# A change to a kernel

A Trainium2 kernel in raw Bass. Each change is traced through the code before it is run; then its result is given, and at the end why.

## The inputs

From the reference program:

~~~python
D_MODEL = 1024
BATCH = 1
SEQ = 256
DEPTH = 2
DEC_BATCH = 8
DEC_SEQ = 1
PAST_LEN = 256
PAGE_SIZE = 128
NSA_HEADS = 8
NSA_GROUPS = 2
NSA_HPG = NSA_HEADS // NSA_GROUPS
HEAD_DIM = 64
SCALE = HEAD_DIM ** -0.5
CMP_LEN = 32
CMP_STRIDE = 16
CMP_HID = 2 * HEAD_DIM
SEL_LEN = 64
N_SEL = 16
WINDOW = 512
Q_BLOCK = 128
GLA_HEADS = 4
GLA_DK = D_MODEL // 4 // GLA_HEADS
GLA_DV = D_MODEL // 2 // GLA_HEADS
GLA_RANK = 16
GLA_TAU = 16.0
GLA_CHUNK = 64
D_FF = 4 * D_MODEL
N_KV_SLOTS = 4
ROPE_THETA = 10000.0
EPS = 1e-5
BIG = 1e6
DN_ALPHA = (2.0 * DEPTH) ** 0.25
DN_BETA = (8.0 * DEPTH) ** -0.25
SPLIT_SIZES = (NSA_HEADS * HEAD_DIM, 6 * NSA_GROUPS * HEAD_DIM, 3 * NSA_HEADS,
               GLA_HEADS * GLA_DK, GLA_HEADS * GLA_DK, GLA_HEADS * GLA_DV,
               GLA_RANK, GLA_HEADS * GLA_DV, 2 * D_MODEL)
SPLIT_POINTS = tuple(int(v) for v in np.cumsum(SPLIT_SIZES)[:-1])
D_IN = sum(SPLIT_SIZES)
kernel_name = 'nsa_gla_parallel_deepnorm_decode_step'
~~~

The reference program's inputs, by name, type and shape:

~~~text
x_prompt: float32 [1, 256, 1024]
x_sample: float32 [8, 1, 1024]
cache_nsa_kv: float32 [20, 2, 128, 4, 2, 64]
cache_win_kv: float32 [8, 2, 256, 2, 2, 64]
state_gla: float32 [8, 2, 4, 64, 128]
page_table: int32 [8, 2]
ln_in_g: float32 [1024]
ln_in_b: float32 [1024]
w_in: float32 [2, 1024, 4904]
cmp_k_pe: float32 [2, 32, 64]
cmp_k_w1: float32 [2, 2048, 128]
cmp_k_w2: float32 [2, 128, 64]
cmp_v_pe: float32 [2, 32, 64]
cmp_v_w1: float32 [2, 2048, 128]
cmp_v_w2: float32 [2, 128, 64]
gla_w_a2: float32 [2, 16, 256]
gla_b_a: float32 [2, 256]
gla_norm_g: float32 [2, 128]
w_nsa_up: float32 [2, 512, 1024]
w_gla_up: float32 [2, 512, 1024]
w_out: float32 [2, 1024, 1024]
ln1_g: float32 [2, 1024]
ln1_b: float32 [2, 1024]
mlp_w1: float32 [2, 1024, 4096]
mlp_w2: float32 [2, 4096, 1024]
ln2_g: float32 [2, 1024]
ln2_b: float32 [2, 1024]
~~~

## The kernel

This version passes the check below. Parts that the changes do not touch are left out, as marked.

~~~python
from contextlib import ExitStack
import concourse.bass as bass
from concourse import mybir
F32 = mybir.dt.float32
F32R = mybir.dt.float32r
I32 = mybir.dt.int32
ALU = mybir.AluOpType
ACT = mybir.ActivationFunctionType
AX = mybir.AxisListType.X
D = 1024
KD = D // 128
SEQ, NS = 256, 8
NT = SEQ + NS
LAYERS = 2
HEADS, GROUPS, HD = 8, 2, 64
# ... lines 16 to 18 left out
NWIN = 15
# ... lines 20 to 33 left out
C_ID, C_ONE, C_ROT, C_CAUS, C_TRI, C_MID, C_AFT, C_GM = (128 * i for i in range(8))
C_COS = 1024
C_SIN = C_COS + NT
C_CADD = C_SIN + NT
# ... lines 38 to 40 left out
C_EPS = C_KD + 8
C_N = C_EPS + 1
V_L1G, V_L1B, V_L2G, V_L2B, V_GN, V_PEK, V_PEV, V_N = 0, 8, 16, 24, 32, 33, 49, 65
class Banks:
    def __init__(self, plan, ready, done, banks):
        self.plan, self.ready, self.done, self.banks = plan, ready, done, banks
        self.total = len(plan)
        self.at = {name: i for i, name in enumerate(plan)}
# ... lines 49 to 59 left out
        self.sem, self.per = sem, per_layer
    def at(self, l, n):
        return l * self.per + n
# ... lines 63 to 66 left out
def build(nc, A, O):
    RING = 4
    TILES = 61
    T_Q, T_KV, T_GLA, T_GR, T_CMP, T_MG, T_UP, T_OUT, T_M1, T_M2 = 0, 2, 5, 9, 11, 13, 21, 25, 29, 45
# ... lines 71 to 96 left out
    with ExitStack() as ctx:
        def sb(name, shape, dt=F32):
            return ctx.enter_context(nc.sbuf_tensor(name, shape, dt))
        def pb(name):
            return ctx.enter_context(nc.psum_tensor(name, [128, 512], F32))
        def sem(name):
            return ctx.enter_context(nc.semaphore(name))
# ... lines 104 to 113 left out
        mgT = sb("mgT", [128, 16, NT])
# ... lines 115 to 137 left out
        ident, ones = cst[:, C_ID:C_ID + 128], cst[:, C_ONE:C_ONE + 128]
        epsc = cst[:, C_EPS:C_EPS + 1]
        ptab = sb("ptab", [1, 16], I32)
        hT = sb("hT", [128, KD, NT])
# ... lines 142 to 164 left out
        sq = mgT[:, 8:16, :]
# ... lines 166 to 182 left out
        lv = sb("lv", [128, V_N])
# ... lines 184 to 203 left out
        Qflat = sb("Qz", [128, 2 * NS * 64 + 72])
        Qz = Qflat[:, 0:2 * NS * 64].rearrange("p (r s x) -> p r s x", r=2, s=NS)
        C64 = sb("C64", [64, NWIN])
        s64 = sb("s64", [64, 12])
        PTflat = sb("PTs", [128, 4 * 64 + 24])
        PTs = PTflat[:, 0:256].rearrange("p (n r) -> p n r", n=4)
        so_sb = PTflat[:, 0:256].rearrange("p (a n) -> p a n", a=2)
        PTcs = sb("PTcs", [NWIN, 64 + 24])
        An = sb("An", [64, 2, 8])
        Pnflat = sb("Pn", [8, 2 * 64 + 24])
        Pn = Pnflat[:, 0:128].rearrange("p (r n) -> p r n", r=2)
        xla = sb("xla", [128, 3, 256])
        lla = tmp(768).rearrange("p (g n) -> p g n", g=3)
        ela = sb("ela", [128, 2, 8])
        wprod = pflat[:, 768:1024].rearrange("p (b n) -> p b n", b=2)
        wsum = [xla[:, j, :].rearrange("p (b n) -> p b n", b=2) for j in range(2)]
        qsflat = sb("qsz", [128, 2 * NS * 2 + 32])
# ... lines 221 to 226 left out
        rr = tmp(512)
        go_sb = tmp(512)
        kz = go_sb[0:NS, :].rearrange("p (s n) -> p s n", s=2)
# ... lines 230 to 235 stand in the diff
        sc = Banks(sc_plan, sem("sc_ready"), sem("sc_done"), [pb("sc0"), pb("sc1")])
        ob = Banks(o_plan, sem("o_ready"), sem("o_done"), [pb("o0"), pb("o1")])
        w_landed = [sem(f"w_landed{i}") for i in range(RING)]
        m2_part = Steps(sem("m2_part"), 12)
        const_in, tables_in = sem("const_in"), sem("tables_in")
        x_in = sem("x_in")
# ... lines 242 to 246 left out
        mixers_done = Steps(sem("mixers_done"), 1)
        val_in = Steps(sem("val_in"), 16 * NS)
        val_copied = Steps(sem("val_copied"), NS)
# ... lines 250 to 256 stand in the diff
        dve_link.per, act_link.per = DVE_LINKS, ACT_LINKS
        h_ready = Steps(sem("h_ready"), 16)
        h_hi_d, h_lo_d = Steps(sem("h_hi_d"), 8), Steps(sem("h_lo_d"), 8)
# ... lines 260 to 312 left out
        TG = [(0, 128), (128, 128), (256, NS)]
# ... lines 314 to 329 left out
        def _(sp):
# ... lines 331 to 337 left out
            for l in range(LAYERS):
# ... lines 339 to 356 left out
                def cached(s):
# ... lines 358 to 360 left out
                    for pg in range(2):
                        page = sp.value_load(ptab[0:1, 2 * s + pg:2 * s + pg + 1], min_val=0, max_val=A["cache_nsa_kv"].shape[0] - 1)
                        src = A["cache_nsa_kv"][bass.ds(page, 1), bass.ds(l, 1)].rearrange("a b (i r) j g d -> (a b i) r (j g d)", r=2)
# ... lines 364 to 373 left out
                def cmp_w1(i):
                    dst = wt[slot_of(l, T_CMP + i)][:, :].rearrange("p (k n) -> p k n", k=16)
                    src = wl(("cmp_k_w1", "cmp_v_w1")[i]).rearrange("(k p) n -> p k n", p=128)
# ... lines 377 to 379 left out
                sp.wait_ge(acc.ready, acc.filled(l, "kv5"))
# ... lines 381 to 404 left out
        parts_of = {**{T_Q + i: 4 for i in range(2)}, **{T_CMP + i: 2 for i in range(2)}, **{T_UP + i: 3 for i in range(4)}}
        def landed(l, t):
            return w_landed[slot_of(l, t)], sum(16 * parts_of.get(x % TILES, 1) for x in range(l * TILES + t + 1)
                                                if x % RING == slot_of(l, t))
        @block.gpsimd
        def _(pool):
            pool.memset(vecr[:, :], 0.0).then_inc(ini["zero"], 1)
            pool.wait_ge(ini["zero"], 1)
            pool.dma_start(vecr[0:8, :], A["ln_in_g"].rearrange("(c p) -> c p", p=128)).then_inc(lnv_in, 16)
            pool.dma_start(vecr[8:16, :], A["ln_in_b"].rearrange("(c p) -> c p", p=128)).then_inc(lnv_in, 16)
            pool.memset(small[:, :], 1.0).then_inc(ini["zero"], 1)
            pool.memset(Qz[:, :, :, :], 0.0).then_inc(ini["zero"], 1)
            pool.memset(wsm[:, :, :], 0.0).then_inc(ini["zero"], 1)
            pool.memset(qsflat[:, :], 0.0).then_inc(ini["zero"], 1)
            pool.memset(PTflat[:, 256:280], 0.0).then_inc(ini["zero"], 1)
            pool.memset(PTcs[:, 64:88], 0.0).then_inc(ini["zero"], 1)
            pool.memset(Pnflat[:, 128:152], 0.0).then_inc(ini["zero"], 1)
# ... lines 422 to 428 stand in the diff
                wv = A["w_in"][bass.ds(l, 1)].rearrange("a (k p) n -> p (a k) n", p=128)
                pool.wait_ge(mixers_done.sem, mixers_done.at(l, 1))
                pool.dma_start(wsm[:, :, 0:RANK], wv[:, :, OFF_LR:OFF_LR + RANK]).then_inc(wsm_in.sem, 16)
# ... lines 432 to 458 left out
                for j in range(2):
                    pool.wait_ge(*landed(l, T_CMP + j))
                    w = wt[slot_of(l, T_CMP + j)][:, :].rearrange("p (m b n) -> p m b n", m=8, b=2)
                    for m in range(8):
                        col = lv[:, V_PEK + 16 * j + 2 * m:V_PEK + 16 * j + 2 * m + 2][:, :, None].to_broadcast([128, 2, 128])
# ... lines 464 to 466 left out
                        if m > 0:
                            pool.wait_ge(pe_sum.sem, pe_sum.at(l, 15 * j + 2 * m))
                            nc.gpsimd.tensor_tensor(wsum[j], wsum[j], wprod, ALU.add).then_inc(pe_sum.sem, 1)
# ... lines 470 to 482 left out
                def chunk_sums(i, res):
                    for c in range(1, KD):
                        for n, (dst, src, sem_, v) in enumerate(((sumx, hT, res.sem, res.at(l, c + 1)), (sumq, sq, ln_sq.sem, ln_sq.at(l, 8 * i + c + 1)))):
                            pool.wait_ge(sem_, v)
                            if c > 1:
                                pool.wait_ge(ln_sum.sem, ln_sum.at(l, 14 * i + 2 * c - 3 + n))
# ... lines 489 to 495 stand in the diff
        @block.tensor
        def _(pe):
            mm = nc.tensor.matmul
            pe.wait_ge(const_in, 16)
# ... lines 500 to 521 stand in the diff
                    pe.wait_ge(sem_, value)
                def take(bk, name):
                    wait(bk.done, bk.free(l, name))
                    return bk.bank(name)
                def chunk(name, w, n, mv, k0=0, kn=KD, free=True, first=True, last=True, m=128):
                    bank = acc.bank(name)
                    if free:
                        pe.wait_ge(acc.done, acc.free(l, name))
                    for k in range(kn):
                        ins = mm(bank[0:m, 0:NT], w(k, n), mv(k), start=(first and k == 0), stop=(last and k == kn - 1))
                    if last:
                        ins.then_inc(acc.ready, 1)
# ... lines 534 to 543 left out
                def split_chunk(name, w, n, hi, lo, k0=0, kn=KD, first=True, last=True):
                    bank = acc.bank(name)
                    if first:
                        wait(acc.done, acc.free(l, name))
# ... lines 548 to 551 left out
                    if last:
                        ins.then_inc(acc.ready, 1)
                    return ins
                def split_pair(names, w, hi, lo, wait_k):
                    banks = [take(acc, name) for name in names]
                    for k in range(KD):
                        wait_k(k)
                        for n in range(2):
# ... lines 560 to 563 left out
                            if k == KD - 1:
                                ins.then_inc(acc.ready, 1)
                def gate_chunk(e):
                    name, n = gate_name(e), e % 2
                    hi, lo = gate_hi(e), wlo[slot_of(l, gate_tile(e))]
                    wait(gate_lo_d.sem, gate_lo_d.at(l, e + 1))
                    split_chunk(name, ((lambda k, _: hi[:, k, :]), (lambda k, _: lo[:, k, 128 * n:128 * n + 128])), n,
                                lambda k: x_hi[:, k, :], lambda k: x_lo[:, k, :])
# ... lines 572 to 585 left out
                def rotate(i):
                    src, name = (qT[:, i, :], f"q{i}") if i < 4 else (kvT[:, 2 * (i - 3), :], f"kv{2 * (i - 3)}")
# ... lines 588 to 590 left out
                def rows_tr(i):
# ... lines 592 to 594 left out
                    c0, n = TG[i // 2]
# ... lines 596 to 615 left out
                for s in range(NS):
# ... lines 617 to 622 left out
                    for n in range(4):
                        src = stg[s % 3][:, n, 256:384] if n < 2 else stw[:, s % 3, n - 2, :]
# ... lines 625 to 638 left out
                for i in range(6):
                    c0, n = TG[i // 2]
# ... lines 641 to 708 left out
                def values(p):
# ... lines 710 to 715 left out
                    for br in range(2):
                        for kb in range(t + 1):
                            for g in range(2):
                                c0 = (3 + 2 * br) * 128 + 64 * g
# ... lines 720 to 740 left out
                def sample_values():
# ... lines 742 to 745 left out
                    for a in range(2):
                        quads = [(4 * a + j, b[32 * j:32 * j + 32, 128 * a:128 * a + 128]) for j in range(4)]
                        for br in range(2):
                            c0 = (3 + 2 * br) * 128
# ... lines 750 to 804 left out
                def gla_values(t):
# ... lines 806 to 812 left out
                    for ch in range(2):
# ... lines 814 to 817 left out
                        for h2 in range(2):
                            for hp in range(2):
                                c0 = 128 * hp + 64 * ch
# ... lines 821 to 823 left out
                            if ch == 1:
                                ins.then_inc(ob.ready, 1)
                def sample_update(i):
                    wait(kz_d.sem, kz_d.at(l, i + 1))
                    b = take(tb, f"SU{i}")
                    for a in range(2):
                        for hp in range(2):
                            for h2 in range(2):
                                h, c0 = 2 * hp + h2, 256 * a + 128 * hp
                                ins = mm(b[64 * h2:64 * h2 + 64, c0:c0 + 128], kz[:, a, 64 * h:64 * h + 64],
                                         gltok[0:NS, 2, 256 + 128 * h:384 + 128 * h], start=True, stop=True)
                    ins.then_inc(tb.ready, 1)
                def sample_output():
                    wait(qs_d.sem, qs_d.at(l, 1))
                    wait(tb.done, tb.emptied(l, "SU3"))
                    b = take(ob, "gos")
                    for a in range(2):
                        for hp in range(2):
                            c0 = 256 * a + 128 * hp
                            for j in range(4):
                                s = 4 * a + j
                                ins = mm(b[32 * j:32 * j + 32, c0:c0 + 128], qsflat[:, 2 * (NS * hp + s):2 * (NS * hp + s) + 32], Sst[:, s, hp, :], start=True, stop=True)
                    ins.then_inc(ob.ready, 1)
                def sample_output_tr():
                    wait(ob.done, ob.emptied(l, "gos"))
                    b = take(tb, "gost")
                    for n in range(4):
                        ins = tr(b[:, 128 * n:128 * n + 128], go_sb[:, 128 * n:128 * n + 128], 0, 128)
                    ins.then_inc(tb.ready, 1)
                for k in range(9):
# ... lines 854 to 856 left out
                        compressed_tr(1)
                    if k >= 1:
                        prob_tr(2 * k - 2)
# ... lines 860 to 867 stand in the diff
                        log_decays()
                        compressed_tr(0)
                    elif k == 1:
# ... lines 871 to 892 left out
                        sample_output_tr()
                    elif k == 8:
                        head_squares(1)
# ... lines 896 to 901 stand in the diff
                w = tile_in(T_UP)
                for n in range(2):
                    chunk(f"up{2 * n}", w, n, lambda k: onT[:, k, :], kn=4)
# ... lines 905 to 911 left out
                def norm_sums(i):
                    for n, (name, src) in enumerate((("m", sumx), ("v", sumq))):
                        b = take(sc, f"ln{i + 1}{name}")
                        wait(ln_sum.sem, ln_sum.at(l, 14 * i + 13 + n))
                        mm(b[:, 0:NT], ones, src, start=True, stop=True).then_inc(sc.ready, 1)
# ... lines 917 to 933 left out
                for cg in range(4):
                    for kg in range(4):
# ... lines 936 to 938 left out
                        for n in range(2):
                            ins = split_chunk(f"m2_{2 * cg + n}", w, n, lambda k: hid_hi[:, 8 * kg + k, :], lambda k: hid_lo[:, 8 * kg + k, :],
                                              first=(kg == 0), last=(kg == 3))
                        if kg < 3:
                            ins.then_inc(m2_part.sem, 1)
                norm_sums(1)
            pe.wait_ge(h_ready.sem, LAYERS * 16 + 8)
            for n in range(6):
# ... lines 947 to 953 stand in the diff
        @block.scalar
# ... lines 955 to 963 stand in the diff
                        act.wait_ge(*tile_used(l - 1, TILES - 2 + t))
                    elif t == SPLIT_B + 1:
                        act.wait_ge(acc.ready, acc.filled(l, "mg15"))
                    elif T_Q + 2 <= t < SPLIT_A or t > SPLIT_B + 1:
                        act.wait_ge(*tile_used(l, t - 2))
                    act.wait_ge(*landed(l, t))
                for a in halves:
                    A_(whi[hi_buf(t)][:, 4 * a:4 * a + 4, :],
                       wt[slot_of(l, t)][:, 1024 * a:1024 * a + 1024].rearrange("p (k n) -> p k n", k=4), ACT.Copy).then_inc(w_hi.sem, 1)
# ... lines 973 to 995 stand in the diff
                    links[0] += 1
                    ins.then_inc(act_link.sem, 1)
                    act.wait_ge(act_link.sem, act_link.at(l, links[0]))
                def evac(name, dst, func=ACT.Copy, m=128, **kw):
                    act.wait_ge(acc.ready, acc.filled(l, name))
                    A_(dst, acc.bank(name)[0:m, 0:NT], func, **kw).then_inc(acc.done, 1)
                def split_gate_hi(e):
# ... lines 1003 to 1006 left out
                    A_(gate_hi(e), wt[slot_of(l, t)][:, :].rearrange("p (k n) -> p k n", k=KD)[:, :, 128 * n:128 * n + 128], ACT.Copy).then_inc(gate_hi_d.sem, 1)
                split_hi(l, T_Q + 2)
                chunks = ([(f"q{i}", qT[:, i, :]) for i in range(4)] + [(f"kv{i}", kvT[:, i, :]) for i in range(6)])
                for i, (name, dst) in enumerate(chunks):
                    evac(name, dst)
                    if i % 2 == 1 and 3 <= i // 2 + 2 < SPLIT_A:
                        split_hi(l, i // 2 + 2)
# ... lines 1014 to 1017 left out
                act.wait_ge(ini["zero"], 10)
                act.wait_ge(acc.ready, acc.filled(l, "small"))
                link(A_(small[0:RANK, :], acc.bank("small")[0:RANK, 0:NT], ACT.Copy))
                A_(gateT[:, :], acc.bank("small")[32:56, 0:NT], ACT.Copy).then_inc(acc.done, 1)
# ... lines 1022 to 1024 left out
                for s in range(NS):
                    act.wait_ge(cache_in[s % 3].sem, cache_in[s % 3].at(l, 48 * (s // 3 + 1)))
                    A_(Vs[:, 0, s, :, :], stg[s % 3][:, :, 384:512], ACT.Copy).then_inc(val_copied.sem, 1)
                    if s < 4:
                        evac(f"gla{4 + s}", glT[:, 4 + s, :])
                    else:
                        i = s - 4
                        act.wait_ge(acc.ready, acc.filled(l, f"gr{i}"))
                        link(A_(gre[:, i, :], acc.bank(f"gr{i}")[:, 0:NT], ACT.Exp, scale=-1.0))
                        A_(grT[:, i, :], acc.bank(f"gr{i}")[:, 0:NT], ACT.Copy).then_inc(acc.done, 1)
# ... lines 1035 to 1038 left out
                for br in range(2):
                    A_(P64[:, br, :], sc.bank(f"ssc{br}")[0:64, 0:NKEY], ACT.Exp, scale=SCALE, bias=s64[:, 3 + br:4 + br],
                       accum_out=s64[:, 6 + br:7 + br]).then_inc(sc.done, 1)
                act.wait_ge(acc.done, acc.emptied(l, "gr3"))
                link(A_(gre, gre, ACT.Ln, bias=1.0))
                A_(gre, gre, ACT.Exp, scale=-1.0).then_inc(gre_sig.sem, 1)
                act.wait_ge(tb.done, tb.emptied(l, "gate"))
                A_(gates[:, :, :], gates[:, :, :], ACT.Exp, scale=-1.0).then_inc(gate_exp.sem, 1)
                split_gate_hi(13)
                for j, name in enumerate(("hidk", "hidv")):
# ... lines 1049 to 1051 left out
                    A_(hx[:, j, :], b[:, 0:270], ACT.Identity, bias=hb[:, j:j + 1]).then_inc(sc.done, 1)
                    act.wait_ge(hid_u.sem, hid_u.at(l, j + 1))
                    A_(hy, hy, ACT.Exp, scale=-2.0 * GELU_C).then_inc(hid_e.sem, 1)
                def gate_sigmoid(i):
                    m = mgT[:, i, :]
                    evac(f"mg{i}", m, ACT.Exp, scale=-1.0)
                    act.wait_ge(acc.done, acc.emptied(l, f"mg{i}"))
                    link(A_(m, m, ACT.Ln, bias=1.0))
                    A_(m, m, ACT.Exp, scale=-1.0).then_inc(mg_sig.sem, 1)
# ... lines 1061 to 1072 left out
                A_(C64[:, :], sc.bank("ssc2")[0:64, 0:NWIN], ACT.Exp, scale=SCALE, bias=s64[:, 5:6],
                   accum_out=s64[:, 8:9]).then_inc(sc.done, 1)
                def unit_exp(u):
# ... lines 1076 to 1080 left out
                    A_(PS[:, u % 2, 0, 0:n], b[:, 0:n], ACT.Exp, scale=SCALE, bias=st[:, u % 2, 2:3],
                       accum_out=st[:, u % 2, 4:5]).then_inc(u_half.sem, 1)
                    A_(PS[:, u % 2, 1, 0:n], b[:, 256:256 + n], ACT.Exp, scale=SCALE, bias=st[:, u % 2, 3:4],
                       accum_out=st[:, u % 2, 5:6]).then_inc(sc.done, 1)
                def sample_values():
                    act.wait_ge(ob.ready, ob.filled(l, "so"))
                    A_(so_sb, ob.bank("so")[:, 0:256].rearrange("p (a n) -> p a n", a=2), ACT.Copy).then_inc(ob.done, 1)
                def sample_outputs():
                    act.wait_ge(ob.ready, ob.filled(l, "gos"))
                    A_(go_sb, ob.bank("gos")[:, :], ACT.Copy).then_inc(ob.done, 1)
                def log_decays():
# ... lines 1092 to 1094 left out
                    A_(lla[:, :, :], lla[:, :, :], ACT.Ln, bias=1.0).then_inc(la_e.sem, 1)
                def decays(t):
# ... lines 1097 to 1103 left out
                    A_(EB[:, 2, :, :], B[:, :, 1, :], ACT.Exp, scale=-1.0).then_inc(sc.done, 1)
                def decays_after(t):
                    act.wait_ge(tb.done, tb.emptied(l, f"aft{t}"))
                    A_(kd, kd, ACT.Exp).then_inc(g_ea.sem, 1)
                def rms_squares(i):
                    n = 512 if i < 2 else 32
                    c0, m = TG[i]
                    if i > 0:
                        act.wait_ge(sc.ready, sc.filled(l, f"rms{i - 1}"))
                    if i == 2:
                        act.wait_ge(tb.done, tb.emptied(l, "gost"))
                        A_(osq[:, 0:n].rearrange("p (h s) -> p h s", h=4), ogT[:, :, c0:c0 + m], ACT.Square).then_inc(r_sq.sem, 1)
                        return
                    for h2 in range(2):
                        name = f"go{i}{h2}"
                        act.wait_ge(ob.ready, ob.filled(l, name))
                        o = ob.bank(name)[:, 0:n // 2].rearrange("p (h t) -> p h t", h=2)
                        ins = A_(osq[:, 0:n].rearrange("p (h t) -> p h t", h=4)[:, h2:4:2, :], o, ACT.Square)
# ... lines 1122 to 1125 left out
                        A_(ogT[:, h2:4:2, c0:c0 + m], o, ACT.Copy).then_inc(ob.done, 1)
                def rms_scale(i):
# ... lines 1128 to 1131 left out
                    A_(rr[:, 0:n], sc.bank(f"rms{i}")[:, 0:n], ACT.Ln, scale=1.0 / DV, bias=epsc).then_inc(sc.done, 1)
                    act.wait_ge(sc.done, sc.emptied(l, f"rms{i}"))
                    A_(rr[:, 0:n], rr[:, 0:n], ACT.Exp, scale=-0.5).then_inc(r_rs.sem, 1)
                def pair_out(p):
                    act.wait_ge(ob.ready, ob.filled(l, f"o{p}"))
                    A_(onT[:, p % 4, 128 * (p // 4):128 * (p // 4) + 128], ob.bank(f"o{p}")[:, 0:128], ACT.Copy).then_inc(ob.done, 1)
                for k in range(9):
                    if k < 8:
                        unit_exp(2 * k)
# ... lines 1141 to 1148 stand in the diff
                        log_decays()
                    elif k == 1:
                        act.wait_ge(tb.done, tb.emptied(l, "elas"))
                        A_(ela[:, :, :], ela[:, :, :], ACT.Exp, scale=1.0 / TAU).then_inc(ela_d.sem, 1)
# ... lines 1153 to 1165 left out
                    elif k == 8:
                        rms_scale(1)
                        rms_squares(2)
# ... lines 1169 to 1174 stand in the diff
                act.wait_ge(ob.done, ob.emptied(l, "o7"))
                act.wait_ge(tb.done, tb.emptied(l, "sot"))
                A_(u_hi[:, 0:4, :], onT[:, :, :], ACT.Copy).then_inc(u_hi_d.sem, 1)
                split_hi(l, T_UP + 1)
                act.wait_ge(og_d.sem, og_d.at(l, 3))
                A_(u_hi[:, 4:8, :], ogT, ACT.Copy).then_inc(u_hi_d.sem, 1)
                def merged_hi(i):
                    act.wait_ge(up_m.sem, up_m.at(l, i + 1))
                    A_(m_hi[:, i, :], mgT[:, i, :], ACT.Copy).then_inc(m_hi_d.sem, 1)
                for i in range(16):
# ... lines 1185 to 1189 left out
                    if i >= 3 and i % 2 == 1:
                        split_hi(l, T_UP + (i - 3) // 4 + 2, ((i - 3) // 2 % 2,))
                merged_hi(7)
                split_hi(l, T_UP + 5, (1,))
                def square(i, res, c):
                    act.wait_ge(res.sem, res.at(l, c + 1))
                    A_(sq[:, c, :], hT[:, c, :], ACT.Square).then_inc(ln_sq.sem, 1)
                def norm(i, vb):
                    act.wait_ge(sc.ready, sc.filled(l, f"ln{i + 1}m"))
                    A_(mu, sc.bank(f"ln{i + 1}m")[:, 0:NT], ACT.Copy, scale=1.0 / D).then_inc(sc.done, 1)
                    act.wait_ge(sc.ready, sc.filled(l, f"ln{i + 1}v"))
                    A_(rs, sc.bank(f"ln{i + 1}v")[:, 0:NT], ACT.Copy, scale=1.0 / D).then_inc(sc.done, 1)
                    act.wait_ge(ln_var.sem, ln_var.at(l, i + 1))
                    link(A_(rs, rs, ACT.Ln, bias=epsc))
                    A_(rs, rs, ACT.Exp, scale=-0.5).then_inc(ln_rs.sem, 1)
                    for c in range(KD):
                        act.wait_ge(ln_sc.sem, ln_sc.at(l, 8 * i + c + 1))
                        A_(hT[:, c, :], hT[:, c, :], ACT.Identity, bias=lv[:, vb + c:vb + c + 1]).then_inc(h_ready.sem, 1)
                        if i == 0:
                            act.wait_ge(h_ready.sem, h_ready.at(l, 9 + c))
                            A_(h_hi[:, c, :], hT[:, c, :], ACT.Copy).then_inc(h_hi_d.sem, 1)
# ... lines 1211 to 1221 left out
                split_hi(l, T_M1 + 1)
                norm(0, V_L1B)
                for i in range(32):
# ... lines 1225 to 1227 left out
                    act.wait_ge(acc.done, acc.emptied(l, f"m1_{i}"))
                    A_(hid_hi[:, i, :], yb[:, i % 2, :], ACT.Square).then_inc(hid_hi_d.sem, 1)
                    if i % 2 == 1:
                        split_hi(l, T_M1 + i // 2 + 2)
                act.wait_ge(hid_lo_d.sem, hid_lo_d.at(l, 32))
                for t in range(16):
# ... lines 1234 to 1240 left out
                    if t < 14:
                        split_hi(l, T_M2 + t + 2)
                    elif l + 1 < LAYERS:
                        split_hi(l + 1, t - 14)
                norm(1, V_L2B)
                assert links[0] == act_link.per, links[0]
# ... lines 1247 to 1269 stand in the diff
                    V.tensor_tensor(wlo[slot_of(l, t)][:, 4 * a:4 * a + 4, :], wt[slot_of(l, t)][:, 1024 * a:1024 * a + 1024].rearrange("p (k n) -> p k n", k=4),
                                    whi[hi_buf(t)][:, 4 * a:4 * a + 4, :], ALU.subtract).then_inc(w_lo.sem, 1)
# ... lines 1272 to 1295 stand in the diff
                    links[0] += 1
                    ins.then_inc(dve_link.sem, 1)
                    dve.wait_ge(dve_link.sem, dve_link.at(l, links[0]))
# ... lines 1299 to 1301 left out
                def split_gate_lo(e):
# ... lines 1303 to 1305 left out
                    V.tensor_tensor(wlo[slot_of(l, t)][:, :, cols], wt[slot_of(l, t)][:, :].rearrange("p (k n) -> p k n", k=KD)[:, :, cols],
                                    gate_hi(e), ALU.subtract).then_inc(gate_lo_d.sem, 1)
                if l > 0:
                    split_lo(l, T_Q + 1)
                for t in range(T_Q + 2, SPLIT_A):
                    split_lo(l, t)
# ... lines 1312 to 1314 left out
                dve.wait_ge(h_ready.sem, h_ready.at(l, 8))
                V.tensor_copy(lv[:, :], b[:, 0:V_N]).then_inc(tb.done, 1)
                cos, sin = cst[:, C_COS:C_COS + NT], cst[:, C_SIN:C_SIN + NT]
                def rotated(i, n):
                    b = tr_in(f"rope{i}")
                    src, dst = (qT[:, i, :], qR[:, i, :]) if i < 4 else (kvT[:, 2 * (i - 3), :],) * 2
                    link(V.tensor_tensor(tmpA[:, :], b[:, 0:NT], sin, ALU.mult))
                    V.tensor_tensor(dst, src, cos, ALU.mult).then_inc(tb.done, 1)
                    dve.wait_ge(tb.done, tb.emptied(l, f"rope{i}"))
                    V.tensor_tensor(dst, dst, tmpA[:, :], ALU.add).then_inc(q_rot.sem, 1)
# ... lines 1325 to 1340 left out
                dve.wait_ge(ini["zero"], 10)
                for r, q in enumerate((qT, qR)):
                    for g in range(2):
                        c0 = r * NS * 64 + 4 * g
# ... lines 1345 to 1423 left out
                for t in range(2):
                    S = CS[:, t, :, :]
                    add = cst[:, C_CADD + 15 * t:C_CADD + 15 * t + 15][:, None, :].to_broadcast([128, 4, NWIN])
# ... lines 1427 to 1541 left out
                def sample_state(i):
# ... lines 1543 to 1546 left out
                    for a in range(2):
                        for hp in range(2):
                            s, c0 = 2 * i + a, 256 * a + 128 * hp
                            ins = V.scalar_tensor_tensor(Sst[:, s, hp, :], Sst[:, s, hp, :], ela[:, hp, s:s + 1], b[:, c0:c0 + 128], ALU.mult, ALU.add)
                    ins.then_inc(tb.done, 1)
                def sample_rows_in():
                    b = tr_in("sot")
                    for g in range(2):
                        for a in range(2):
                            src = b[64 * g:64 * g + 64, 128 * a:128 * a + 128].rearrange("p (j x) -> p x j", j=4)[:, 4 * g:4 * g + 4, :]
                            ins = V.tensor_copy(onT[64 * g:64 * g + 64, :, SEQ + 4 * a:SEQ + 4 * a + 4], src)
                    ins.then_inc(tb.done, 1)
                def sample_outputs_in():
                    b = tr_in("gost")
                    for a in range(2):
                        for hp in range(2):
                            src = b[:, 256 * a + 128 * hp:256 * a + 128 * hp + 128].rearrange("p (j x) -> p x j", j=4)[:, 0:2, :]
                            ins = V.tensor_copy(ogT[:, 2 * hp:2 * hp + 2, SEQ + 4 * a:SEQ + 4 * a + 4], src)
                    ins.then_inc(tb.done, 1)
                def head_norm(i):
                    c0, m = TG[i]
# ... lines 1568 to 1646 left out
                for i in range(8):
                    for a in range(2):
                        dve.wait_ge(acc.done, acc.emptied(l, f"up{2 * i + a}"))
                        m = mgT[:, 8 * a + i, :]
                        link(V.tensor_tensor(m, m, upb[:, a, :], ALU.mult))
                    V.tensor_tensor(mgT[:, i, :], mgT[:, i, :], mgT[:, 8 + i, :], ALU.add).then_inc(up_m.sem, 1)
# ... lines 1653 to 1658 left out
                def residual(name, res, i):
                    dve.wait_ge(acc.done, acc.emptied(l, f"{name}{i}"))
                    V.scalar_tensor_tensor(hT[:, i, :], hT[:, i, :], ALPHA, yb[:, i % 2, :], ALU.mult, ALU.add).then_inc(res.sem, 1)
                def norm(i, vg, res):
# ... lines 1663 to 1667 left out
                    V.tensor_scalar(rs, rs, 0.0, None, ALU.max).then_inc(ln_var.sem, 1)
                    for c in range(KD + 2):
# ... lines 1670 to 1673 left out
                        if c < KD:
                            V.scalar_tensor_tensor(hT[:, c, :], hT[:, c, :], lv[:, vg + c:vg + c + 1], rs, ALU.mult, ALU.mult).then_inc(ln_sc.sem, 1)
                        if i == 0 and c >= 2:
                            dve.wait_ge(h_hi_d.sem, h_hi_d.at(l, c - 1))
                            V.tensor_tensor(h_lo[:, c - 2, :], hT[:, c - 2, :], h_hi[:, c - 2, :], ALU.subtract).then_inc(h_lo_d.sem, 1)
                        if i == 1 and c >= 2 and l + 1 < LAYERS:
                            x_part_lo(l + 1, c - 2)
                for i in range(8):
                    residual("out", res1, i)
                    if i % 2 == 1 and i < 7:
                        split_lo(l, T_OUT + i // 2 + 2)
                split_lo(l, T_M1 + 1)
                norm(0, V_L1G, res1)
                for i in range(32):
# ... lines 1688 to 1691 left out
                    V.tensor_tensor(hid_lo[:, i, :], yb[:, i % 2, :], hid_hi[:, i, :], ALU.subtract).then_inc(hid_lo_d.sem, 1)
                    if i % 2 == 1:
                        split_lo(l, T_M1 + i // 2 + 2)
                for t in range(16):
# ... lines 1696 to 1698 left out
                    if t < 14:
                        split_lo(l, T_M2 + t + 2)
                    elif t == 14 and l + 1 < LAYERS:
                        split_lo(l + 1, T_Q)
                norm(1, V_L2G, res2)
                assert links[0] == dve_link.per, links[0]
# ... lines 1705 to 1711 stand in the diff
       "w_nsa_up", "w_gla_up", "w_out", "ln1_g", "ln1_b", "mlp_w1", "mlp_w2", "ln2_g", "ln2_b"]
OUTS = [("y_prompt", (1, SEQ, D)), ("y_sample", (NS, 1, D)), ("nsa_kv_prompt", (1, LAYERS, SEQ, 4, GROUPS, HD)),
        ("win_kv_prompt", (1, LAYERS, SEQ, 2, GROUPS, HD)), ("gla_state_prompt", (1, LAYERS, GH, DK, DV)),
        ("nsa_kv_sample", (NS, LAYERS, 1, 4, GROUPS, HD)), ("win_kv_sample", (NS, LAYERS, PAST, 2, GROUPS, HD)),
        ("gla_state_sample", (NS, LAYERS, GH, DK, DV))]
def constants(np):
# ... lines 1718 to 1731 left out
    half = HD // 2
    inv = np.float32(10000.0) ** (-np.arange(half, dtype=np.float32) / np.float32(half))
    pos = np.concatenate([np.arange(SEQ), np.full(NS, PAST)]).astype(np.float32)
    ang = (pos[None, :] * inv[i % half][:, None]).astype(np.float32)
# ... lines 1736 to 1747 left out
def kernel(**inputs):
# ... lines 1749 to 1754 left out
    A = {n[3:]: nc.dram_tensor(n, a.shape, mybir.dt.from_np(a.dtype), kind="ExternalInput").ap() for n, a in arrays.items()}
# ... lines 1756 to 1759 left out
~~~

## The check

Each version is built for the chip and then run in the instruction-level simulator with its race detector on. The run must end, and the outputs must be finite and agree with the reference within bounds. A version can fail by a data race, a semaphore race, a deadlock, NaN or inf, wrong values, a read of memory that it has not written, or a refusal by the build. The simulator fills memory that was never written with NaN and refuses most reads of bytes that still belong to an earlier tile.

## Change 1, to the kernel above

~~~diff
--- before.py
+++ after.py
@@ -230,6 +230,8 @@
         upb = qT[:, 0:2, :]
         yb, mu, rs, musq = onT[:, 0:2, :], onT[:, 2, :], onT[:, 3, :], onT[:, 0, :]
         sumx, sumq = mu, rs
+        xst = sb("xst", [128, 3, 4])
+        xsq = mgT[:, 12:16, :].rearrange("p a b -> p (a b)")[:, 0:1024]
         xin = mgT[:, 0:12, :].rearrange("p a b -> p (a b)")[:, 0:3072].rearrange("p (g f) -> p g f", g=3)
         acc = Banks(acc_plan, sem("acc_ready"), sem("acc_done"), [pb("acc0"), pb("acc1")])
         tb = Banks(t_plan, sem("tr_ready"), sem("tr_done"), [pb("tr0"), pb("tr1")])
@@ -250,7 +252,7 @@
         state_in = Steps(sem("state_in"), 64)
         gate_in = Steps(sem("gate_in"), 16)
         stored = sem("stored")
-        ini = {n: sem("in_" + n) for n in ("add", "tr", "trc", "sum", "mu", "cen", "sq", "var", "rs", "h", "zero")}
+        ini = {n: sem("in_" + n) for n in ("tr", "trc", "sum", "cen", "sq", "var", "rs", "sc", "zero")}
         dve_link = Steps(sem("dve_link"), 0)
         act_link = Steps(sem("act_link"), 0)
         DVE_LINKS, ACT_LINKS = LINKS
@@ -422,7 +424,7 @@
             pool.memset(xla[:, 2, :], 0.0).then_inc(ini["zero"], 1)
             pool.memset(gates[:, 2, :], 0.0).then_inc(ini["zero"], 1)
             pool.wait_ge(ini["zero"], 10)
-            pool.wait_ge(ini["trc"], 7)
+            pool.wait_ge(ini["trc"], 1)
             for l in range(LAYERS):
                 def row(name, pat, **kw):
                     return A[name][bass.ds(l, 1)].rearrange(pat, **kw)
@@ -489,7 +491,7 @@
                             nc.gpsimd.tensor_tensor(dst, src[:, 0, :] if c == 1 else dst, src[:, c, :], ALU.add).then_inc(ln_sum.sem, 1)
                 chunk_sums(0, res1)
                 chunk_sums(1, res2)
-            pool.wait_ge(ini["trc"], 13)
+            pool.wait_ge(ini["trc"], 7)
             pool.dma_start(O["y_prompt"][0].rearrange("(g p) f -> p g f", p=128), xin[:, 0:2, :]).then_inc(stored, 16)
             pool.dma_start(O["y_sample"].rearrange("s t f -> (s t) f"), xin[0:NS, 2, :]).then_inc(stored, 16)
             pool.wait_ge(stored, 16 * (STORES * LAYERS + 2))
@@ -500,22 +502,20 @@
             pe.wait_ge(x_in, 64)
             def tr(out, in_, p0, np_):
                 return nc.tensor.transpose(out, in_, cst[p0:p0 + np_, C_ID + p0:C_ID + p0 + np_])
-            for n in range(6):
-                g, half = n // 2, n % 2
-                if n >= 2:
-                    pe.wait_ge(ini["trc"], n - 1)
-                m = TG[g][1]
-                for c in range(4):
-                    ins = tr(tb.banks[n % 2][:, 128 * c:128 * c + m], xin[0:m, g, (4 * half + c) * 128:(4 * half + c) * 128 + 128], 0, m)
-                ins.then_inc(ini["tr"], 1)
-            pe.wait_ge(ini["trc"], 5)
             pe.wait_ge(lnv_in, 32)
             tr(tb.banks[0][:, 0:V_N], vecr[:, :], 0, V_N).then_inc(ini["tr"], 1)
-            pe.wait_ge(ini["trc"], 7)
-            pe.wait_ge(ini["add"], 3)
-            mm(sc.banks[0][:, 0:NT], ones, sq[:, 0, :], start=True, stop=True).then_inc(ini["sum"], 1)
-            pe.wait_ge(ini["add"], 6)
-            mm(sc.banks[1][:, 0:NT], ones, sq[:, 0, :], start=True, stop=True).then_inc(ini["var"], 1)
+            first = [acc.banks[0], acc.banks[1], ob.banks[0], ob.banks[1], sc.banks[0], sc.banks[1]]
+            for g, (c0, m) in enumerate(TG):
+                pe.wait_ge(ini["sc"], g + 1)
+                for c in range(6):
+                    ins = tr(first[c][:, c0:c0 + m], xin[0:m, g, 128 * c:128 * c + 128], 0, m)
+            ins.then_inc(ini["tr"], 1)
+            for c in range(6, 8):
+                if c == 6:
+                    pe.wait_ge(ini["trc"], 1)
+                for g, (c0, m) in enumerate(TG):
+                    ins = tr(tb.banks[c % 2][:, c0:c0 + m], xin[0:m, g, 128 * c:128 * c + 128], 0, m)
+                ins.then_inc(ini["tr"], 1)
             pe.wait_ge(tables_in, 16)
             for l in range(LAYERS):
                 def wait(sem_, value):
@@ -860,8 +860,6 @@
                         prob_tr(2 * k - 1)
                     if k < 8:
                         gate_chunk(2 * k + 14 if k < 7 else 27)
-                    if k < 6:
-                        gate_chunk(2 * k + 15)
                     if 1 <= k < 8:
                         values(k - 1)
                     if k == 0:
@@ -896,6 +894,8 @@
                         values(7)
                     if k in updates_at:
                         sample_update(updates_at[k])
+                    if k < 6:
+                        gate_chunk(2 * k + 15)
                 head_squares(2)
                 wait(ob.done, ob.emptied(l, "o7"))
                 wait(og_d.sem, og_d.at(l, 3))
@@ -947,7 +947,7 @@
                 g, half = n // 2, n % 2
                 c0, m = TG[g]
                 if n >= 2:
-                    pe.wait_ge(ini["trc"], 6 + n)
+                    pe.wait_ge(ini["trc"], n)
                 for c in range(4):
                     ins = tr(tb.banks[n % 2][0:m, 128 * c:128 * c + 128], hT[:, 4 * half + c, c0:c0 + m], 0, 128)
                 ins.then_inc(ini["tr"], 1)
@@ -955,9 +955,6 @@
         def _(act):
             A_ = nc.scalar.activation
             act.preload_act_table_set("natural_log_exp_and_others")
-            act.sem_inc(acc.done, 2)
-            act.sem_inc(sc.done, 2)
-            act.sem_inc(ob.done, 2)
             def split_hi(l, t, halves=(0, 1)):
                 if 0 in halves:
                     if t in (T_Q, T_Q + 1) and l > 0:
@@ -973,23 +970,27 @@
             def x_part_hi(l, c):
                 act.wait_ge(h_ready.sem, h_ready.at(l, c + 1))
                 A_(x_hi[:, c, :], hT[:, c, :], ACT.Copy).then_inc(x_hi_d.sem, 1)
+            act.wait_ge(tables_in, 16)
+            for g, (c0, m) in enumerate(TG):
+                act.wait_ge(ini["cen"], g + 1)
+                if g > 0:
+                    act.wait_ge(ini["sq"], g)
+                A_(xsq[0:m, :], xin[0:m, g, :], ACT.Square, accum_out=xst[0:m, g, 2:3]).then_inc(ini["sq"], 1)
+                act.wait_ge(ini["sq"], g + 1)
+                A_(xst[0:m, g, 3:4], xst[0:m, g, 2:3], ACT.Ln, scale=1.0 / D, bias=epsc[0:m, :]).then_inc(ini["var"], 1)
+                act.wait_ge(ini["var"], g + 1)
+                A_(xst[0:m, g, 3:4], xst[0:m, g, 3:4], ACT.Exp, scale=-0.5).then_inc(ini["rs"], 1)
             split_hi(0, T_Q)
-            act.wait_ge(ini["sum"], 1)
-            A_(mu, sc.banks[0][:, 0:NT], ACT.Copy, scale=1.0 / D).then_inc(ini["mu"], 1)
-            act.wait_ge(ini["cen"], 1)
-            A_(sq[:, 0:4, :], hT[:, 0:4, :], ACT.Square).then_inc(ini["sq"], 1)
-            act.wait_ge(ini["cen"], 2)
-            A_(sq[:, 4:8, :], hT[:, 4:8, :], ACT.Square).then_inc(ini["sq"], 1)
-            split_hi(0, T_Q + 1)
-            act.wait_ge(tables_in, 16)
-            act.wait_ge(ini["var"], 1)
-            A_(rs, sc.banks[1][:, 0:NT], ACT.Ln, scale=1.0 / D, bias=epsc).then_inc(ini["rs"], 1)
-            act.wait_ge(ini["rs"], 1)
-            A_(rs, rs, ACT.Exp, scale=-0.5).then_inc(ini["rs"], 1)
+            first = [acc.banks[0], acc.banks[1], ob.banks[0], ob.banks[1], sc.banks[0], sc.banks[1], tb.banks[0], tb.banks[1]]
+            act.wait_ge(ini["trc"], 1)
             for c in range(KD):
-                act.wait_ge(ini["cen"], c + 3)
-                A_(hT[:, c, :], hT[:, c, :], ACT.Identity, bias=lv[:, 8 + c:9 + c]).then_inc(h_ready.sem, 1)
+                act.wait_ge(ini["tr"], 2 if c < 6 else c - 3)
+                A_(hT[:, c, :], first[c][:, 0:NT], ACT.Identity, scale=lv[:, c:c + 1], bias=lv[:, 8 + c:9 + c]).then_inc(h_ready.sem, 1)
                 x_part_hi(0, c)
+                if c in (1, 3, 5):
+                    act.sem_inc((acc, ob, sc)[c // 2].done, 2)
+                if c == 3:
+                    split_hi(0, T_Q + 1)
             for l in range(LAYERS):
                 links = [0]
                 def link(ins):
@@ -1141,8 +1142,6 @@
                         unit_exp(2 * k + 1)
                     if k < 8:
                         gate_sigmoid(2 * k + 2 if k < 7 else 15)
-                    if k < 6:
-                        gate_sigmoid(2 * k + 3)
                     if 1 <= k < 8:
                         pair_out(k - 1)
                     if k == 0:
@@ -1169,6 +1168,8 @@
                         pair_out(7)
                     if 2 * k + 16 < GATES:
                         split_gate_hi(2 * k + 16)
+                    if k < 6:
+                        gate_sigmoid(2 * k + 3)
                     if 2 * k + 17 < GATES:
                         split_gate_hi(2 * k + 17)
                 rms_scale(2)
@@ -1247,23 +1248,9 @@
         @block.vector
         def _(dve):
             V = nc.vector
-            dve.sem_inc(tb.done, 2)
             dve.sem_inc(mixers_done.sem, 1)
-            for n in range(6):
-                g, half = n // 2, n % 2
-                c0, m = TG[g]
-                dve.wait_ge(ini["tr"], n + 1)
-                V.tensor_copy(hT[:, 4 * half:4 * half + 4, c0:c0 + m],
-                              tb.banks[n % 2][:, :].rearrange("p (c t) -> p c t", c=4)[:, :, 0:m]).then_inc(ini["trc"], 1)
-            dve.wait_ge(ini["tr"], 7)
-            V.tensor_copy(lv[:, :], tb.banks[0][:, 0:V_N]).then_inc(ini["trc"], 1)
             def bc(a, n):
                 return a[:, None, :].to_broadcast([128, n, NT])
-            def add_chunks(a, n0):
-                for n, half in enumerate((4, 2, 1)):
-                    src = a if n == 0 else sq
-                    V.tensor_tensor(sq[:, 0:half, :], src[:, 0:half, :], src[:, half:2 * half, :], ALU.add).then_inc(ini["add"], 1)
-                    dve.wait_ge(ini["add"], n0 + n + 1)
             def split_lo(l, t, halves=(0, 1)):
                 for a in halves:
                     dve.wait_ge(w_hi.sem, w_hi.at(l, 2 * split_no(t) + a + 1))
@@ -1272,24 +1259,34 @@
             def x_part_lo(l, c):
                 dve.wait_ge(x_hi_d.sem, x_hi_d.at(l, c + 1))
                 V.tensor_tensor(x_lo[:, c, :], hT[:, c, :], x_hi[:, c, :], ALU.subtract).then_inc(x_lo_d.sem, 1)
-            dve.wait_ge(ini["trc"], 7)
-            add_chunks(hT, 0)
-            split_lo(0, T_Q, (0,))
-            dve.wait_ge(ini["mu"], 1)
-            for c in (0, 4):
-                V.tensor_tensor(hT[:, c:c + 4, :], hT[:, c:c + 4, :], bc(mu, 4), ALU.subtract).then_inc(ini["cen"], 1)
-            split_lo(0, T_Q, (1,))
-            dve.wait_ge(ini["sq"], 2)
-            add_chunks(sq, 3)
-            split_lo(0, T_Q + 1)
-            dve.wait_ge(ini["cen"], 2)
-            dve.wait_ge(ini["rs"], 2)
+            def centre(g):
+                m = TG[g][1]
+                V.tensor_reduce(xst[0:m, g, 0:1], xin[0:m, g, :], AX, ALU.add).then_inc(ini["sum"], 1)
+                dve.wait_ge(ini["sum"], 2 * g + 1)
+                V.tensor_scalar(xst[0:m, g, 1:2], xst[0:m, g, 0:1], 1.0 / D, None, ALU.mult).then_inc(ini["sum"], 1)
+                dve.wait_ge(ini["sum"], 2 * g + 2)
+                V.tensor_scalar(xin[0:m, g, :], xin[0:m, g, :], xst[0:m, g, 1:2], None, ALU.subtract).then_inc(ini["cen"], 1)
+            def scaled(g):
+                m = TG[g][1]
+                dve.wait_ge(ini["cen"], g + 1)
+                dve.wait_ge(ini["rs"], g + 1)
+                V.tensor_scalar(xin[0:m, g, :], xin[0:m, g, :], xst[0:m, g, 3:4], None, ALU.mult).then_inc(ini["sc"], 1)
+            dve.wait_ge(x_in, 64)
+            centre(0)
+            centre(1)
+            scaled(0)
+            centre(2)
+            scaled(1)
+            scaled(2)
+            dve.wait_ge(ini["tr"], 1)
+            V.tensor_copy(lv[:, :], tb.banks[0][:, 0:V_N]).then_inc(ini["trc"], 1)
+            split_lo(0, T_Q)
             for c in range(KD):
-                V.scalar_tensor_tensor(hT[:, c, :], hT[:, c, :], lv[:, c:c + 1], rs, ALU.mult, ALU.mult).then_inc(ini["cen"], 1)
-                if c >= 2:
-                    x_part_lo(0, c - 2)
-            x_part_lo(0, 6)
-            x_part_lo(0, 7)
+                x_part_lo(0, c)
+                if c == 5:
+                    split_lo(0, T_Q + 1)
+            dve.wait_ge(h_ready.sem, h_ready.at(0, 8))
+            dve.sem_inc(tb.done, 2)
             for l in range(LAYERS):
                 links = [0]
                 def link(ins):
@@ -1705,7 +1702,7 @@
             for n in range(6):
                 g, half = n // 2, n % 2
                 m = TG[g][1]
-                dve.wait_ge(ini["tr"], 8 + n)
+                dve.wait_ge(ini["tr"], 5 + n)
                 V.tensor_copy(xin[0:m, g, 512 * half:512 * half + 512], tb.banks[n % 2][0:m, :]).then_inc(ini["trc"], 1)
 INS = ["x_prompt", "x_sample", "cache_nsa_kv", "cache_win_kv", "state_gla", "page_table", "ln_in_g", "ln_in_b", "w_in",
        "cmp_k_pe", "cmp_k_w1", "cmp_k_w2", "cmp_v_pe", "cmp_v_w1", "cmp_v_w2", "gla_w_a2", "gla_b_a", "gla_norm_g",
~~~

### Trace

1. The diff in order:
- New `xst` (48 bytes per partition) and `xsq` on `mgT[:, 12:16]`; `ini` loses add, mu, h and gains sc.
- Pool waits: `trc` 7→1 before the layers, 13→7 at the end.
- PE prologue: the `vecr` transpose comes first, then token-major `xin` into eight PSUM banks; the statistics matmuls are gone.
- PE and ACT layer loops: `gate_chunk(2 * k + 15)` and `gate_sigmoid(2 * k + 3)` move towards the end of iteration k.
- PE final waits `6 + n`→`n`.
- ACT: the three early `sem_inc` go; new square/Ln/Exp per group; scale and bias are applied from PSUM, with bank releases at c = 1, 3, 5.
- DVE: `centre`, `scaled`, the `lv` copy, the x splits, then `tb.done` += 2; final waits `8 + n`→`5 + n`.

2. Extents. `mgT` rows are 264 floats. `xin` takes the first 3072 of 12·264 = 3168; `xsq` starts at 3168 and takes 1024 of 1056. They are disjoint. In PSUM, groups write columns 0:128, 128:256 and 256:264, inside one 512-float bank.

3. DVE statistics. `dve.wait_ge(x_in, 64)` precedes the first `xin` read. centre(0) raises `sum` to 1, waits 1, raises it to 2, waits 2, then subtracts in place, `cen` = 1. centre(1) uses 3 and 4, `cen` = 2; centre(2) uses 5 and 6, `cen` = 3. The mean is read only after its completion count, as the Trainium skill's VectorE page demands for a same-engine scalar operand. Each pointer scalar is fp32 [m,1], which that engine takes. The positional order of `tensor_reduce(..., AX, ALU.add)` has no printed counterpart; it names an axis and an op, and the Trainium skill does not say the order.

4. ACT statistics. For g = 0 it waits `cen` ≥ 1, squares into `xsq` with the accumulator to `xst[..2:3]`, waits `sq` 1, Ln to column 3, waits `var` 1, Exp in place, `rs` = 1. For g = 1 the overwrite of `xsq` follows `sq` ≥ 1. g = 2 ends at `rs` = 3. `epsc` lies in `cst`; ACT waits `tables_in` 16 first, as the old Ln did. Could scaled(g) overwrite `xin` under the Square? It waits `rs` ≥ g+1, which follows Square through two waits. Closed. With D = 1024 the result is (x−mean)·(var+eps)^−0.5.

5. DVE and ACT progress. DVE runs centre 0, centre 1, scaled 0 (rs 1), centre 2, scaled 1 (rs 2), scaled 2 (rs 3). ACT needs only `cen` 1, 2, 3 for these, each issued before the DVE wait that needs its result. No cycle.

6. PE prologue. After `lnv_in` 32, `vecr` goes to tb bank 0, `tr` = 1. Then `sc` ≥ 1, 2, 3 gate six transposes each; only the last of the eighteen increments, `tr` = 2. The Trainium skill's TensorE page states matmuls complete in program order, so 2 covers all six banks. Chunk 6 waits `trc` 1, so the DVE read of `lv` from bank 0 is over; it gives `tr` = 3. Chunk 7 uses tb bank 1, `tr` = 4. ACT waits 2 for c = 0..5, 3 at c = 6, 4 at c = 7. Each bank it reads is complete, and PE is writing other banks. No collision.

7. Values. The transpose puts features on partitions; `scale=lv[:, c:c + 1]` holds `ln_in_g` rows 0..7 and `bias=lv[:, 8 + c:9 + c]` holds `ln_in_b`. ACT waits `trc` 1, so `lv` is written. ScalarE reads PSUM and writes SBUF, both legal; all operands cover 128 partitions. Group 2 has 8 rows, but its outputs are 128 partitions by 8 columns, so `[:, 0:NT]` is fully written.

8. Bank releases. Is `act.sem_inc` ahead of the ACT read? A `sem_inc` does not await engine completion. But `x_part_hi(0, c)` starts with `act.wait_ge(h_ready.sem, h_ready.at(l, c + 1))`. At c = 1 that is 2, so both acc reads are finished; at c = 3 it is 4, for ob; at c = 5 it is 6, for sc. For tb, DVE waits `h_ready` 8 before `sem_inc`, which covers chunks 6 and 7. All closed. Each receives 2 before anyone can hold a bank, so no other increment competes.

9. Prologue deadlock. ACT does `split_hi(0, T_Q)` before the trc wait; DVE copies `lv` before `split_lo(0, T_Q)`. ACT at c = 3 does `split_hi(0, T_Q + 1)`, after `x_part_hi(0, 3)`. DVE asks for it only after `x_part_lo(0, 5)`, whose input ACT gives at c = 5. ACT waits on none of DVE's splits there. The split order T_Q, T_Q+1 is kept.

10. Counts at the end. `tr` stands at 4, so final copies wait 5..10. `trc` stands at 1; PE n = 2 reuses bank 0 after copy 0, `trc` = 2 = n; n = 5 needs copy 3, `trc` = 5. Pool waits 1+6 = 7. All agree.

11. Pool's earlier start. With `trc` ≥ 1 the transpose of `vecr` is finished, so new vectors may land there. `xin` is still live then. The printed Pool writes go to `wsm`, `wprod`, `wsum`; none is in `mgT`. Lines 432 to 458 are left out.

12. The gate move. Pairing: chunk e fills mg(e−12). For k = 0 PE does chunks 14 and, at the end, 15; ACT evacuates mg2, later mg3. k = 5 gives 24, 25 and mg12, mg13; k = 6 and 7 give 26 and 27 alone. The acc order stays 14, 15, 16, provided no other acc user sits between; none is printed in the loop. Link counts are unchanged, since every sigmoid still runs.

13. Does a cycle arise? ACT now does split_gate_hi(2k+16), waits for chunk 2k+15, then split_gate_hi(2k+17). Chunk 2k+15 comes after PE's `sample_update`, which needs `kz_d` and a tb bank. At k = 0 chunk 15 needs `gate_lo_d` 16, from a split made before the loop or in the unprinted lines 1061 to 1072. At k = 1 chunk 17 needs split 17, issued at the end of ACT iteration 0. A cycle would need DVE to put split_gate_lo(2k+17) ahead of work that PE wants in iteration k. That DVE order is in 1568 to 1646, left out; no printed line shows it.

14. Should split_gate_hi(2k+16) overwrite a buffer chunk 2k+15 still reads? Its opening, lines 1003 to 1006, is left out, so a guard may or may not stand there. A guard that counts the buffer's last reader would not depend on the sigmoid's position. With chunk 14 the same-parity reader, ACT has already evacuated it by sigmoid(2k+2). For split 2k+17, sigmoid(2k+3) has evacuated chunk 2k+15 first. For alternating buffers the order is safe even without a guard.

15. Weighing. The prologue closes in values, banks and counts. The riskiest new access is ACT reading borrowed PSUM banks before their release; the wait on `h_ready.at(l, c + 1)` closes it. The remaining doubt is a deadlock through the unprinted DVE order of gate splits. The forecast is a pass.

Verdict before the run: it passes the check (chance of passing: 77 in 100).

### Result

The version passed the check. It also gave the right result on a Trainium2 chip.

## Why change 1 passed

A near version failed with a data race:

~~~text
PsumBankConflict: PSUM bank conflict (core 0): PE WRITE(acc1) and the earlier Activation READ(acc1) both use PSUM bank 1, partitions 0-31, and nothing orders them: the earlier instruction is Activation instruction #14 and engine PE is only synchronized with Activation instructions through #13.
Prior Instruction I-8904 : ACT Activation wait:S[in_tr]>=2 out=[dt.float32@hT_set+264:[[2112, 128], [1, 264]]] in=[dt.float32@acc1_set:[[512, 128], [1, 264]], dt.float32@lv_set+9:[[65, 128], [1, 1]], dt.float32@lv_set+1:[[65, 128], [1, 1]], 0] func=ActivationFunctionType.Identity  update:S[h_ready]++1
[cut]
~~~

From that version to this one:

~~~diff
--- before.py
+++ after.py
@@ -982,7 +982,4 @@
                 A_(xst[0:m, g, 3:4], xst[0:m, g, 3:4], ACT.Exp, scale=-0.5).then_inc(ini["rs"], 1)
             split_hi(0, T_Q)
-            act.sem_inc(acc.done, 2)
-            act.sem_inc(sc.done, 2)
-            act.sem_inc(ob.done, 2)
             first = [acc.banks[0], acc.banks[1], ob.banks[0], ob.banks[1], sc.banks[0], sc.banks[1], tb.banks[0], tb.banks[1]]
             act.wait_ge(ini["trc"], 1)
@@ -991,4 +988,6 @@
                 A_(hT[:, c, :], first[c][:, 0:NT], ACT.Identity, scale=lv[:, c:c + 1], bias=lv[:, 8 + c:9 + c]).then_inc(h_ready.sem, 1)
                 x_part_hi(0, c)
+                if c in (1, 3, 5):
+                    act.sem_inc((acc, ob, sc)[c // 2].done, 2)
                 if c == 3:
                     split_hi(0, T_Q + 1)
~~~

The riskiest place is the reuse of PSUM banks that the layers own. PE puts the transposed input into acc, ob and sc banks, and ACT reads them with `first[c][:, 0:NT]`. A bank may be handed out only after both reads of its pair have completed.

`x_part_hi(0, c)` opens with `act.wait_ge(h_ready.sem, h_ready.at(l, c + 1))`. Only then comes `act.sem_inc((acc, ob, sc)[c // 2].done, 2)`, at c = 1, 3, 5, with `h_ready` at 2, 4, 6.

The near version put the three `sem_inc` lines before the reads. The message names the read of acc1 into hT+264 with lv+1, which is c = 1, against a PE write of acc1. PE was synchronized only through Activation instruction #13. Counting nine statistics instructions, two for `split_hi(0, T_Q)`, then the c = 0 pair, the c = 1 read is #14. PE's write likely comes from the first layer's first chunks, whose wait on `acc.done` the early increment had already met; the producing line is not named.

The rule comes from the message and from the Trainium skill's page "PSUM — Partial Sum Buffer": two engines on one bank and quadrant must be ordered, and a sequencer increment with no covering wait or drain of its engine before it does not mark an engine instruction's completion.

The trace in hindsight. The forecast was right. Step 8 decided it: it asked whether the release ran ahead of the read and closed it with the `h_ready` wait. The near version has that wait too, but its increments stand ahead of it, so the order of the two is what it shows to matter. Step 11 is false in "The printed Pool writes go to `wsm`, `wprod`, `wsum`": `chunk_sums` also writes `sumx` and `sumq`. Those lie in `onT`, outside `xin`, so its conclusion stands. Steps 11, 12, 13 and 14 rested on left-out lines: Pool's early work, the other acc users, the DVE order of gate splits, and the gate buffers. The pass settles these for the simulator, and the chip run gave the right result. The operand order of `tensor_reduce` in step 3 is settled too.

To carry over. When a prologue borrows PSUM banks that a later allocator owns, check that the issuing engine waits for completion of the last read of each bank, whichever engine made it (an explicit drain also serves for its own reads), before the `sem_inc` that frees it. Count that wait per bank pair.
